# A change to a kernel

A Trainium2 kernel in raw Bass. Each change is traced through the code before it is run; then its result is given, and at the end why.

## The inputs

From the reference program:

~~~python
D_MODEL = 1024
BATCH = 1
SEQ = 256
DEPTH = 1
HEAD_DIM = 64
DIL_GROUPS = ((128, 1), (512, 4), (2048, 16))
A_HEADS_PER_GROUP = 4
A_HEADS = A_HEADS_PER_GROUP * len(DIL_GROUPS)
A_OUT = A_HEADS_PER_GROUP * HEAD_DIM
B_HEADS = 4
B_V_DIM = 2 * HEAD_DIM
B_OUT = B_HEADS * B_V_DIM
C_HEADS = 4
C_OUT = C_HEADS * HEAD_DIM
IDX_HEADS = 8
IDX_DIM = 64
TOPK_MAX = 256
D_FF = 2816
NUM_BUCKETS = 32
MAX_DISTANCE = 2048
BIAS_HEADS = A_HEADS + B_HEADS + C_HEADS
Q_BLOCK = 128
RMS_EPS = 1e-6
A_QKV_COLS = 3 * A_HEADS * HEAD_DIM
B_QK_COLS = 4 * B_HEADS * HEAD_DIM
B_V_COLS = B_HEADS * B_V_DIM
C_COLS = C_HEADS * HEAD_DIM + 2 * HEAD_DIM
IDX_COLS = IDX_HEADS * IDX_DIM + IDX_DIM + IDX_HEADS
GATE_COLS = 3 * D_MODEL
N_IN = A_QKV_COLS + B_QK_COLS + B_V_COLS + C_COLS + IDX_COLS + GATE_COLS
CTX_LEN = 256
GRID_W = 64
HY_WIDTH = 512
HY_BANDS = 16
HY_EMB = 2 * HY_BANDS + 1
HY_FILTER_ORDER = 64
HY_DECAY_TARGET = 1e-2
HY_DECAY_SHORT = 0.3
HY_DECAY_LONG = 1.5
def setup_inputs(seed=0):
    out = dict(first_inputs(seed))
    for name, value in second_inputs(seed + 1).items():
        if name != "x":
            out[name + "_2"] = value
    return out
def setup_inputs(seed=0):
    import zlib
    import numpy as np
    out = dict(_drawn_inputs(seed))
    spreads = {}
    factors = {'diff_lambda': 3.464,
     'hy_conv_b_2': 3.187,
     'hy_ffn_b1_2': 4.201,
     'hy_ffn_b2_2': 2.736,
     'hy_freq_2': 7.518,
     'rw_ln_b_2': 7.163}
    for name, (base, spread) in spreads.items():
        noise = np.random.default_rng([zlib.crc32(name.encode()), seed]).standard_normal(out[name].shape)
        drawn = base * np.exp(spread * noise) if base else spread * noise
        out[name] = jnp.asarray(drawn.astype(out[name].dtype))
    for name, factor in factors.items():
        out[name] = (out[name] * factor).astype(out[name].dtype)
    return out
~~~

## The kernel

This version passes the check below. Parts that the changes do not touch are left out, as marked.

~~~python
import math
from contextlib import ExitStack
import concourse.bass as bass
import numpy as np
from concourse import mybir
P = 128
T = 256
TT = T // P
D = 1024
KC = D // P
D_FF = 2816
FC = D_FF // P
HD = 64
# ... lines 14 to 25 left out
RW_WIDTH = 512
# ... lines 27 to 41 left out
        self.src, self.first = [], {}
    def mark(self, name):
        self.first[name] = len(self.src)
# ... lines 45 to 78 left out
class Chain:
    def __init__(self, eng, sem):
        self.eng, self.sem, self.n = eng, sem, 0
    def __call__(self, ins):
        self.n += 1
        ins.then_inc(self.sem, 1)
        self.eng.wait_ge(self.sem, self.n)
    def add(self, ins):
        self.n += 1
        ins.then_inc(self.sem, 1)
    def sync(self):
        self.eng.wait_ge(self.sem, self.n)
# ... lines 91 to 141 left out
    xn, ss, ps = g.xn, g.ss, g.ps
# ... lines 143 to 181 left out
        self.nc, self.g, self.S, self.src, self.xn, self.j = nc, g, S, src, xn, j
# ... lines 183 to 201 left out
        t, half = q // 2, q % 2
# ... lines 203 to 207 left out
        t, half = q // 2, q % 2
# ... lines 209 to 227 left out
    order = [(0, 0), (1, 0), (0, 1), (1, 1)]
    def __init__(self, nc, g, S, src, gain, pair, first):
        self.nc, self.g, self.S, self.src, self.gain, self.pair, self.first = nc, g, S, src, gain, pair, first
    def quarter(self, q, k):
        t, half = self.order[q]
# ... lines 233 to 236 left out
        for q, (t, half) in enumerate(self.order):
# ... lines 238 to 244 left out
        nc, g, S = self.nc, self.g, self.S
# ... lines 246 to 258 left out
        nc, g, S = self.nc, self.g, self.S
# ... lines 260 to 271 left out
def setup_phase(nc, g, I):
    with ExitStack() as ctx:
        S = Sems(nc, ctx, "setup")
        rows = ctx.enter_context(nc.sbuf_tensor("vec_rows", [P, 2, P], F32))
        buckets = ctx.enter_context(nc.sbuf_tensor("buckets", [NUM_BUCKETS, BIAS_HEADS + DIST], F32))
        dmask = ctx.enter_context(nc.sbuf_tensor("dist_mask", [BIAS_HEADS, DIST], F32))
        wide = ctx.enter_context(nc.sbuf_tensor("wide_rows", [12, T], F32))
        dbias = g.dist_bias
        lamv = ctx.enter_context(nc.sbuf_tensor("lam_rows", [P, 4 * HD + 8], F32))
# ... lines 281 to 327 left out
            nc.tensor.transpose(g.ps[:, 1, 0:NB], rows[0:NB, 1, :], g.ident[0:NB, 0:NB]).then_inc(S["cols"], 1)
# ... lines 329 to 352 left out
        S = Sems(nc, ctx, name)
# ... lines 354 to 359 left out
        xt, ps = g.xt2, g.ps
        first = g.stream.first[name]
# ... lines 362 to 365 left out
        tiles = list(range(first, down0 + pairs))
# ... lines 367 to 496 left out
        self.nc, self.g, self.S, self.pr, self.parts, self.i0, self.n = nc, g, S, pr, parts, i0, n
# ... lines 498 to 538 left out
QT_CHUNKS = ([(A_COL + P * i, "qk_gain", 0 if i < 6 else 1) for i in range(12)]
# ... lines 540 to 543 left out
def mixer_phase(nc, g):
    with ExitStack() as ctx:
        S = Sems(nc, ctx, "mix")
        def sb(name, shape):
            return ctx.enter_context(nc.sbuf_tensor(name, shape, F32))
        pr = sb("proj", [P, TT, N_IN])
        ps = g.ps
# ... lines 551 to 553 left out
        with ExitStack() as inner:
# ... lines 555 to 574 left out
            def _(act):
                entry.act(act)
                act.wait_ge(S1["rstd"], 1)
                def copy(k):
                    wait_used(g, act, in0 + k)
                    dst, src = copy_out(k)
                    for t in range(TT):
                        ins = nc.scalar.activation(dst[:, t], src[:, t], ACT.Copy, scale=g.ss[:, 6 + t:7 + t])
                    ins.then_inc(S1["copied"], 1)
# ... lines 584 to 591 left out
def mixer_attention(nc, g, pr, gate0, n_gates):
    with ExitStack() as ctx:
        S = Sems(nc, ctx, "att")
        def sb(name, shape):
            return ctx.enter_context(nc.sbuf_tensor(name, shape, F32))
        ps = g.ps
        qt = sb("qt", [P, len(QT_CHUNKS), T])
        hs = sb("head_sums", [P, TT, 48])
        parts = [ctx.enter_context(nc.sbuf_tensor(f"gate_{part}", [P, 2, WT // 4], F32R)) for part in ("whi", "wlo")]
        gates = Gates(nc, g, S, pr, parts, gate0, n_gates)
        with ExitStack() as inner:
# ... lines 603 to 618 left out
            order = plain + [i for i in range(len(QT_CHUNKS)) if i not in plain]
# ... lines 620 to 686 left out
                    nc.vector.tensor_copy(bias_pairs[:, n], ps[:, 4 + n % 3, :]).then_inc(S1["flipped"], 1)
# ... lines 688 to 736 left out
        S = Sems(nc, ctx, "idx")
        def sb(name, shape):
            return ctx.enter_context(nc.sbuf_tensor(name, shape, F32))
        relu = sb("relu", [P, 2, 2, T])
        wix = sb("wix", [P, TT, IDX_HEADS])
        ps = g.ps
# ... lines 743 to 800 left out
        ch(nc.vector.match_replace(out=wk, in_to_replace=top[:], in_values=src, imm_value=-3e38))
# ... lines 802 to 816 left out
def softmax_units(nc, g, pr, qt, score, keep, gates):
    with ExitStack() as ctx:
        S = Sems(nc, ctx, "sm")
        def sb(name, shape):
            return ctx.enter_context(nc.sbuf_tensor(name, shape, F32))
# ... lines 822 to 825 left out
        ps, o = g.ps, g.o
# ... lines 827 to 860 left out
        def _(pe):
# ... lines 862 to 886 left out
            def outputs(i):
# ... lines 888 to 891 left out
                for j in range(n_turn[u]):
                    for kt in range(t + 1):
# ... lines 894 to 898 left out
                        first = n == 0 if joint else kt == 0
# ... lines 900 to 1034 left out
def column_product(nc, g, pe, i, bank, entry=None):
# ... lines 1036 to 1051 left out
def turn_rows(nc, g, pe, S, src, dst_name, n, bank0=0):
    q = 0
    for t in range(TT):
        for half in range(n // 4):
# ... lines 1056 to 1062 left out
def turned_place(g, dst, q, n, bank0=0):
    t, half = q // (n // 4), q % (n // 4)
    return (dst[:, 4 * half:4 * half + 4, P * t:P * t + P],
            g.ps[:, bank0 + q % 2, :].rearrange("p (k n) -> p k n", k=4))
def turned_hi(nc, g, act, S, pair, dst_name, n, bank0=0):
# ... lines 1068 to 1070 left out
def turned_lo(nc, g, dve, S, pair, dst_name, n, bank0=0):
# ... lines 1072 to 1078 left out
        S = Sems(nc, ctx, "mo")
        def sb(name, shape):
            return ctx.enter_context(nc.sbuf_tensor(name, shape, F32))
        ps, o = g.ps, g.o
# ... lines 1083 to 1261 left out
def token_product(nc, g, pe, lhs, i0, n_tiles, k0=0):
# ... lines 1263 to 1279 left out
    def sb(name, shape):
        return ctx.enter_context(nc.sbuf_tensor(name, shape, F32))
    g.ps = ctx.enter_context(nc.psum_tensor("ps", [P, 8, 512], F32))
# ... lines 1283 to 1288 left out
    g.scale, g.shift = sb("scale", [P, 3, KC]), sb("shift", [P, 3, KC])
# ... lines 1290 to 1309 left out
def first_block(nc, g, I, ctx, dump=None):
    with ExitStack() as mine:
        def sb(name, shape):
            return mine.enter_context(nc.sbuf_tensor(name, shape, F32))
# ... lines 1314 to 1344 left out
CH = 32
NCH = T // CH
PAIRS = 4
# ... lines 1348 to 1369 left out
class Modulation:
# ... lines 1371 to 1373 left out
        def sb(nm, shape, scope=ctx):
            return scope.enter_context(nc.sbuf_tensor(f"{name}_{nm}", shape, F32))
        self.nc, self.g, self.I, self.S, self.ps = nc, g, I, S, g.ps
        n, self.of, self.step_of = 0, {}, {}
# ... lines 1378 to 1382 left out
        self.csil, self.rows = sb("csil", [P, KC, 32]), sb("mod_rows", [P, 2, 256])
# ... lines 1384 to 1391 left out
        self.sums = self.inorm[0:96].rearrange("r (j p) -> r j p", j=4)
# ... lines 1393 to 1398 left out
        I, S = self.I, self.S
# ... lines 1400 to 1420 left out
        S = self.S
# ... lines 1422 to 1437 left out
        S = self.S
# ... lines 1439 to 1441 left out
    def pe(self, pe, k):
        S, ps, mm_, fz = self.S, self.ps, self.nc.tensor.matmul, self.fz
# ... lines 1444 to 1545 left out
        S, nc, g = self.S, self.nc, self.g
# ... lines 1547 to 1550 left out
        S, nc = self.S, self.nc
# ... lines 1552 to 1570 left out
    def pool(self, pool):
        S, tt = self.S, self.nc.gpsimd.tensor_tensor
        ch = Chain(pool, S["pool"])
# ... lines 1574 to 1581 left out
        S, g, ps, v, arg, k2 = self.S, self.g, self.ps, self.nc.vector, self.arg, self.k2
# ... lines 1583 to 1616 left out
        S, g, v = self.S, self.g, self.nc.vector
# ... lines 1618 to 1637 left out
def feature_product(g, nc, pe, S, i0, n_chunks, x, banks=4, after={}):
# ... lines 1639 to 1658 left out
def mix_neighbours(v, ch, dst, src, own, prev, nxt, add=None):
# ... lines 1660 to 1669 left out
class UnitKeys:
    def __init__(self, nc, g, I, S, sb, keys, banks, squares=None):
        self.nc, self.g, self.I, self.S, self.keys, self.banks = nc, g, I, S, keys, banks
        self.squares, self.norm = squares or sb("key_squares", [P, PAIRS, T]), sb("key_norm", [RW_HEADS, 2, T])
        self.sum, self.back = sb("head_sum", [P, PAIRS * RW_HEADS]), sb("head_back", [RW_HEADS, RW_WIDTH])
    def load(self, sp):
        sp.dma_start(self.sum[:], self.I["k_headsum"]).then_inc(self.S["key_consts"], 16)
# ... lines 1677 to 1713 left out
def context_phase(nc, g, I, z):
    with ExitStack() as ctx:
        S = Sems(nc, ctx, "ctx")
        def sb(name, shape):
            return ctx.enter_context(nc.sbuf_tensor(name, shape, F32))
        raw, table = sb("ctx_raw", [P, 9, T]), sb("ctx_table", [P, 1])
# ... lines 1720 to 1723 left out
        tiles = range(i0, i0 + 5)
# ... lines 1725 to 1740 left out
        def _(act):
# ... lines 1742 to 1744 left out
            def copy_out(k):
                for n in range(2 * k, min(2 * k + 2, 9)):
                    wait_feature(g, act, S, i0, n, 8)
                    nc.scalar.copy(raw[:, n, :], g.ps[:, n % 4, 0:T]).then_inc(S["fcopied"], 1)
# ... lines 1749 to 1786 left out
def project_phase(nc, g, I, z, zh, yh):
    with ExitStack() as ctx:
        S = Sems(nc, ctx, "proj2")
        def sb(name, shape):
            return ctx.enter_context(nc.sbuf_tensor("pj_" + name, shape, F32))
        raw = sb("raw", [P, 4, T])
# ... lines 1793 to 1796 left out
        ps, hs = g.ps, g.hs
        i0 = g.stream.first["w_in_2"]
        nf, banks = HYC + RWC, 3
        tiles = range(i0, i0 + nf // 2)
# ... lines 1801 to 1811 left out
        def _(pe):
            mm_ = nc.tensor.matmul
# ... lines 1814 to 1853 left out
        def _(act):
            def copy_out(k):
                for n in (2 * k, 2 * k + 1):
# ... lines 1857 to 1859 left out
                    nc.scalar.copy(raw[:, n % 4, :], ps[:, n % banks, 0:T]).then_inc(S["fcopied"], 1)
                if k == 5:
                    act.wait_ge(S["zturn"], 1)
                    for t in range(TT):
                        nc.scalar.copy(zt[:, t], ps[:, 4 + t, :]).then_inc(S["zt"], 1)
# ... lines 1865 to 1874 left out
        def _(dve):
# ... lines 1876 to 1888 left out
            def multiply(h):
                cols = slice(T * h, T * h + T)
# ... lines 1891 to 1897 left out
                v.tensor_tensor(ys[:, 2:4, cols], ys[:, 2:4, cols], cross[:, 2:4], ALU.add).then_inc(S["ys"], 1)
# ... lines 1899 to 1925 left out
def recurrence_phase(nc, g, I, z, store, ctx_only, name):
    with ExitStack() as ctx:
        def sb(n, shape):
            return ctx.enter_context(nc.sbuf_tensor(f"{name}_{n}", shape, F32))
        ar, bk = sb("ar", [P, PAIRS, 2, T]), sb("bk", [P, PAIRS, 2, T])
        tok = sb("tok", [P, 3, TT, RW_WIDTH])
        pc = sb("pc", [P, PAIRS, NCH])
        part = {"tm": sb("tm", [P, NCH, PAIRS, HD]), "rm": sb("rm", [P, NCH, PAIRS, HD])}
        if not ctx_only:
            part |= {"g1": sb("g1", [P, PAIRS, T]), "g2": sb("g2", [P, TT, RW_HEADS, P])}
# ... lines 1936 to 1940 left out
def recurrence_inputs(nc, g, I, z, ar, bk, tok, pc, store, part, st, ctx_only, name, d):
    with ExitStack() as ctx:
        S = Sems(nc, ctx, name + "i")
        def sb(nm, shape):
            return ctx.enter_context(nc.sbuf_tensor(f"{name}i_{nm}", shape, F32))
# ... lines 1946 to 1949 left out
        ps, kk = g.ps, g.kk
        turn0 = 2 if d else 6
        before = States(nc, g, S, store, part, st, ctx_only, 0) if d else None
# ... lines 1953 to 1960 left out
        first, last = (CH - 1, 0) if d else (0, CH - 1)
# ... lines 1962 to 1992 left out
        def _(act):
# ... lines 1994 to 2003 left out
            nc.scalar.activation(grown[:], cum[:], ACT.Exp, scale=DECAY).then_inc(S["exp"], 1)
            nc.scalar.activation(shrunk[:], cum[:], ACT.Exp, scale=-DECAY).then_inc(S["exp"], 1)
            nc.scalar.activation(pc[:], chunked(cum[:])[:, :, :, last], ACT.Exp, scale=DECAY).then_inc(S["exp"], 1)
            q = 0
            for j in range(d, 4):
                for t in range(TT):
                    act.wait_ge(S["tokturn"], q + 1)
                    dst = store["v"][:, t, :] if j == 0 else tok[:, j - 1, t, :]
                    nc.scalar.copy(dst, ps[:, turn0 + q % 2, :]).then_inc(S["tokcopy"], 1)
# ... lines 2013 to 2032 left out
        def _(dve):
# ... lines 2034 to 2056 left out
            dve.wait_ge(S["exp"], 1)
            ch.add(v.tensor_copy(chunked(ar[:, :, 0, :])[:, :, :, first], chunked(kk[:])[:, :, :, first]))
            v.tensor_tensor(chunked(ar[:, :, 0, :])[:, :, :, later], chunked(kk[:])[:, :, :, later],
                            chunked(grown[:])[:, :, :, sooner], ALU.mult).then_inc(S["ready"], 1)
            move_state()
            dve.wait_ge(S["exp"], 2)
            ch.sync()
            v.tensor_tensor(bk[:, :, 0, :], rated[:], shrunk[:], ALU.mult).then_inc(S["bk"], 1)
            move_state()
            dve.wait_ge(S["keys"], 1)
            ch(v.tensor_tensor(bk[:, :, 1, :], keys[:], shrunk[:], ALU.mult))
            move_state()
            dve.wait_ge(S["exp"], 3)
            dve.wait_ge(S["ready"], 2)
            v.tensor_tensor(chunked(ebk[:, 1]), chunked(bk[:, :, 1, :]), pc[:].unsqueeze(3).to_broadcast([P, PAIRS, NCH, CH]),
                            ALU.mult).then_inc(S["ready"], 1)
            if not ctx_only:
                ch(v.tensor_tensor(ar[:, :, 1, :], r, grown[:], ALU.mult))
            if d and not ctx_only:
# ... lines 2076 to 2082 stand in the diff
            return ctx.enter_context(nc.sbuf_tensor(f"{name}c_{nm}", shape, F32))
        S = Sems(nc, ctx, name + "c")
        ps, v = g.ps, nc.vector
# ... lines 2086 to 2130 stand in the diff
            def by_chunks(out, hs, left, right):
# ... lines 2132 to 2146 stand in the diff
                                for e in range(2):
# ... lines 2148 to 2154 stand in the diff
                                        mm = mm_(out[:, 64:96], bb[:, 0], a[:, 0], start=True, stop=True)
                                    elif kind == 1:
                                        mm = mm_(out[:, 64:128], bb[:, 0], a[:, 0:2], start=True, stop=True)
# ... lines 2158 to 2352 stand in the diff
        self.nc, self.g, self.S, self.store, self.part, self.st, self.ctx_only, self.d = nc, g, S, store, part, st, ctx_only, d
        self.moves = NCH if ctx_only else NCH - 1
    def chunk(self, n):
        return NCH - 1 - n if self.d else n
    def pe_step(self, pe, n):
        nc, S, st, ps, part = self.nc, self.S, self.st, self.g.ps, self.part
        k = self.chunk(n)
        pe.wait_ge(S["state"], n + 1)
        if n < self.moves:
            for pr in range(PAIRS):
                for par in range(2):
                    lo = HD * par
                    o0 = 256 * (n % 2) + pr * HD
                    mm = nc.tensor.matmul(ps[lo:lo + HD, 6, o0:o0 + HD], part["tm"][lo:lo + HD, k, pr],
                                          st[lo:lo + HD, n, pr], start=True, stop=True)
            mm.then_inc(S["moved"], 1)
        if self.ctx_only:
            return
        t, c = k // 4, k % 4
        of_t, pr_of = (t, n) if n < PAIRS else (t, n - PAIRS)
        for par in range(2):
            h = 2 * pr_of + par
            nc.tensor.matmul(ps[:, par, 256 * of_t + HD * pr_of:256 * of_t + HD * pr_of + HD], part["g2"][:, of_t, 4 * (pr_of // 2) + 2 * par + pr_of % 2],
                             self.store["v"][:, of_t, HD * h:HD * h + HD], start=n == 0, stop=False, skip_group_check=True)
        for pr in range(PAIRS):
            for par in range(2):
                lo = HD * par
                mm = nc.tensor.matmul(ps[CH * c:CH * c + CH, par, 256 * t + HD * pr:256 * t + HD * pr + HD],
                                      part["g1"][lo:lo + HD, pr, CH * k:CH * k + CH], st[lo:lo + HD, n, pr],
# ... lines 2382 to 2389 left out
    def dve_step(self, dve, n):
        dve.wait_ge(self.S["moved"], n + 1)
        dst = self.store["carry"][:, self.d] if n == NCH - 1 else self.st[:, n + 1]
        o0 = 256 * (n % 2)
        self.nc.vector.tensor_tensor(dst, self.g.ps[:, 6, o0:o0 + 256].rearrange("p (c e) -> p c e", e=HD),
                                     self.part["rm"][:, self.chunk(n)], ALU.add).then_inc(self.S["state"], 1)
# ... lines 2396 to 2407 left out
        S = Sems(nc, ctx, name + "s")
# ... lines 2409 to 2433 left out
def merge_phase(nc, g, I, z, yh, store):
    with ExitStack() as ctx:
        S = Sems(nc, ctx, "mg")
        def sb(name, shape):
            return ctx.enter_context(nc.sbuf_tensor("mg_" + name, shape, F32))
# ... lines 2439 to 2448 left out
        ps, v = g.ps, nc.vector
# ... lines 2450 to 2476 left out
        def _(pe):
            mm_ = nc.tensor.matmul
# ... lines 2479 to 2528 left out
        def _(act):
# ... lines 2530 to 2542 left out
            nc.scalar.copy(g.xt2[0][:, 0:4], yh[:]).then_inc(S["yh_hi"], 1)
# ... lines 2544 to 2546 left out
            for t in range(TT):
                nc.scalar.copy(*branch_rows(0, t)).then_inc(S["yt_hi"], 1)
            split_hi(nc, g, act, out0 + 1)
            def hi(q):
                act.wait_ge(S["mt_turned"], q + 1)
                nc.scalar.copy(*turned_mixed(0, q)).then_inc(S["mt_hi"], 1)
# ... lines 2553 to 2657 left out
def router_phase(nc, g, I, xet, mt, aff):
    with ExitStack() as ctx:
        S = Sems(nc, ctx, "rt")
        def sb(name, shape):
            return ctx.enter_context(nc.sbuf_tensor("rt_" + name, shape, F32))
        rw, iota = sb("w", [P, KC, NE]), g.iota
        st, at = sb("st", [P, TT, 4]), sb("at", [NE, T])
# ... lines 2665 to 2669 left out
        ps, v = g.ps, nc.vector
        gain, shift = g.scale[:, 2, :], g.shift[:, 2, :]
        zero = g.xquarter[:].rearrange("p a n -> p (a n)")
# ... lines 2673 to 2681 left out
        def _(pe):
# ... lines 2683 to 2702 left out
            pe.wait_ge(S["slots"], 1)
# ... lines 2704 to 2717 left out
        def _(act):
            act.wait_ge(S["turned"], 1)
            for k in range(4, 8):
                ins = nc.scalar.activation(xt[:, k], ps[:, k // 2, T * (k % 2):T * (k % 2) + T], ACT.Identity,
                                           scale=gain[:, k:k + 1], bias=shift[:, k:k + 1])
# ... lines 2723 to 2728 left out
            for t in range(TT):
                nc.scalar.copy(xn_hi[:, t], g.xn[:, t]).then_inc(S["xn_hi"], 1)
        @block.gpsimd
        def _(pool):
            nc.gpsimd.memset(zero, 0.0).then_inc(S["zeroed"], 1)
# ... lines 2734 to 2738 left out
        def _(dve):
# ... lines 2740 to 2753 left out
            v.tensor_tensor(aff[:], aff[:], st[:, :, 3:4].to_broadcast([P, TT, NE]), ALU.mult).then_inc(S["aff"], 1)
# ... lines 2755 to 2758 left out
            v.tensor_tensor(sel[:, 0], sel[:, 0], sel[:, 2], ALU.mult).then_inc(S["slots"], 1)
# ... lines 2760 to 2762 left out
            for t in range(TT):
                v.tensor_tensor(pick[:, t], mt[:, t].unsqueeze(2).to_broadcast([P, NE, CAP]),
                                iota[:].unsqueeze(1).to_broadcast([P, NE, CAP]), ALU.is_equal).then_inc(S["pick"], 1)
# ... lines 2766 to 2769 left out
def expert_phase(nc, g, I, xet, mt, aff, out_dram):
    with ExitStack() as ctx:
        S = Sems(nc, ctx, "ex")
        def sb(name, shape):
            return ctx.enter_context(nc.sbuf_tensor("ex_" + name, shape, F32))
# ... lines 2775 to 2781 left out
        ps, v = g.ps, nc.vector
# ... lines 2783 to 2788 left out
        def _(sp):
            for n in range(EX_LATE, NE * TPE, 2):
# ... lines 2791 to 2793 left out
                if n == ER:
                    sp.dma_start(post[:], g.post_dram[0:1, 1].to_broadcast([P, D])).then_inc(S["post"], 16)
# ... lines 2796 to 2800 left out
        def _(pe):
            mm_ = nc.tensor.matmul
            def expert(e):
# ... lines 2804 to 2819 left out
                for c in range(4):
                    cols = hid[:].rearrange("s (p h) -> s h p", h=4)[:, c, :]
# ... lines 2822 to 2861 left out
        def _(dve):
# ... lines 2863 to 2883 left out
            for t in range(TT):
# ... lines 2885 to 2888 left out
                bank = ps[:, 2 * t:2 * t + 2, :].rearrange("p b n -> p (b n)")
                ch(v.scalar_tensor_tensor(tmp[:, t], bank, ss[:, 4 + t:5 + t], post[:], ALU.mult, ALU.mult))
                v.tensor_tensor(g.x[:, t], g.x[:, t], tmp[:, t], ALU.add).then_inc(S["done"], 1)
def second_block(nc, g, I, out_dram, dump=None):
    with ExitStack() as ctx:
        def sb(name, shape):
            return ctx.enter_context(nc.sbuf_tensor(name, shape, F32))
# ... lines 2896 to 2936 left out
def constants_2():
# ... lines 2938 to 2942 left out
    blk16 = i // 16 == j // 16
    masks = []
# ... lines 2945 to 2949 left out
    blkmask = p[:, None] // CH == p[None, :] // CH
# ... lines 2951 to 2984 left out
    g.I = I
# ... lines 2986 to 2999 left out
    arrays, I = {}, {}
# ... lines 3001 to 3003 left out
        I[name] = nc.dram_tensor(f"in_{name}", a.shape, mybir.dt.from_np(a.dtype), kind="ExternalInput").ap()
    for name, a in (constants() | constants_2()).items():
        arrays[name] = a
        I[name] = nc.dram_tensor(name, a.shape, mybir.dt.from_np(a.dtype), kind="ExternalInput").ap()
# ... lines 3008 to 3011 left out
~~~

## The check

Each version is built for the chip and then run in the instruction-level simulator with its race detector on. The run must end, and the outputs must be finite and agree with the reference within bounds. A version can fail by a data race, a semaphore race, a deadlock, NaN or inf, wrong values, a read of memory that it has not written, or a refusal by the build. The simulator fills memory that was never written with NaN and refuses most reads of bytes that still belong to an earlier tile.

## Change 1, to the kernel above

~~~diff
--- before.py
+++ after.py
@@ -2076,7 +2076,7 @@
                 before.dve_outputs(dve)
             if not ctx_only:
                 dve.wait_ge(S["keys_kept"], 1)
-CHUNK_ROUNDS = 10
+CHUNK_ROUNDS = 11
 def recurrence_chunks(nc, g, ar, bk, tok, pc, store, part, ctx_only, name, d):
     with ExitStack() as ctx:
         def sb(nm, shape):
@@ -2086,45 +2086,57 @@
         tm, rm, vtok = part["tm"], part["rm"], store["v"]
         n_raw = 96 if ctx_only else 160
         wide = HD if ctx_only else HD + CH
-        raw = sb("raw", [P, 2, 4, 5 * CH])
-        off = sb("off", [P, 2, 4, CH])
-        spread = sb("spread", [P, 2, 2, 4, P])
-        factor = sb("factor", [P, 2, 4, CH])
-        flipped = sb("flipped", [P, 2, 3, 4, CH])
-        addend, two = sb("addend", [P, 2, 2, 4, CH]), sb("two", [P, 2, 2, 4, CH])
-        yt3 = sb("yt3", [P, 2, 4, CH])
-        f1, coupled, ftil = (sb(nm, [P, 2, 4, wide]) for nm in ("f1", "coupled", "ftil"))
-        km = coupled[:, :, :, 0:HD]
-        g2c = None if ctx_only else sb("g2c", [P, 2, 4, CH])
+        its = [(t, h4) for t in range(TT) for h4 in range(2)]
+        NQ = len(its)
+        raw = sb("raw", [P, NQ, 4, 5 * CH])
+        off = sb("off", [P, NQ, 4, CH])
+        both = sb("both", [P, NQ, 8 * P])
+        front = sb("front", [P, NQ, 12 * CH])
+        pair = sb("pair", [P, NQ, 2, 4, CH])
         eye = g.pat[:, 0:CH]
-        its = [(t, h4) for t in range(TT) for h4 in range(2)]
-        by_dve = [3, 2, 2, 2, 1, 0, 0, 1, 1 if ctx_only else 2, 1 if ctx_only else 2]
+        RAW, SPREAD, FLIPPED, TWO, LOW3, FTIL, KM = 1, 2, 4, 6, 7, 8, 9
+        G2 = KM if ctx_only else KM + 1
+        KEPT, HIGH, YT3, FACTOR, F1, COUPLED, RM = 2, 3, 6, 7, 8, 9, 10
         block = ctx.enter_context(nc.Block(no_gpsimd_drain=True))
+        def by_heads(x):
+            return x.rearrange("p (h n) -> p h n", h=4)
+        def spread(q):
+            return both[:, q].rearrange("p (k h n) -> p k h n", k=2, h=4)
+        def factor(q):
+            return by_heads(both[:, q, 0:P])
+        def coupled(q):
+            return by_heads(both[:, q, P:P + 4 * wide])
+        def ftil(q):
+            return by_heads(both[:, q, 4 * P:4 * P + 4 * wide])
+        def flipped(q):
+            return front[:, q].rearrange("p (k c j) -> p k c j", k=3, c=4)
+        def f1(q):
+            return by_heads(front[:, q, 0:4 * wide])
+        def yt3(q):
+            return pair[:, q, 0]
+        def g2c(q):
+            return pair[:, q, 1]
         def order():
-            for it in range(0, len(its), 2):
-                for r in range(CHUNK_ROUNDS):
-                    for j in range(2):
-                        yield its[it + j], r, it + j
+            for r in range(CHUNK_ROUNDS):
+                for q in range(len(its)):
+                    yield q, r
         def group(i):
             return slice(CH * i, CH * i + CH)
-        def evacuated(n, r):
-            return (n // 2) * sum(by_dve) + sum(by_dve[:r])
         def head_columns(h4, hs):
             h = 4 * h4 + 2 * (hs % 2) + hs // 2
             return slice(HD * h, HD * h + HD)
-        def bank(h4, r):
-            return 4 * h4 + 3 - r % 2
-        def spread_mask(x, n):
-            return x.rearrange("p (c j) -> p c j", c=4).unsqueeze(1).to_broadcast([P, n, 4, CH])
-        def spread_places(s, r):
+        def bank(q, r):
+            return ps[:, 2 * q + (r + 1) % 2, :]
+        def own(q):
+            return ps[:, 2 * q:2 * q + 2, :].rearrange("p e (k n) -> p (e k) n", k=2)
+        def moved(q):
+            return ps[:, 2 * q:2 * q + 2, :].rearrange("p b (c n) -> p (b c) n", c=2)
+        def slots(q, r):
+            return by_heads(bank(q, r)[:, 0:4 * wide])
+        def spread_places(q, r):
             first, k0, n = {1: (0, 0, 8), 2: (P, 0, 8), 3: (P, 1, 4)}[r]
-            return (ps[:, bank(s, r), first:first + CH * n].rearrange("p (m j) -> p m j", j=CH),
-                    spread[:, s].rearrange("p k m (c j) -> p (k m) c j", c=4)[:, 4 * k0:4 * k0 + n])
-        def spread_low(s, r):
-            packed, places = spread_places(s, r)
-            n, rows = packed.shape[1], slice(0, HD)
-            mask = g.blkmask[rows, 0:HD].rearrange("p (c j) -> p c j", c=2).unsqueeze(1).to_broadcast([HD, n, 2, CH])
-            return v.tensor_tensor(places[rows, :, 0:2], packed[rows].unsqueeze(2).to_broadcast([HD, n, 2, CH]), mask, ALU.mult)
+            return (bank(q, r)[:, first:first + CH * n].rearrange("p (m j) -> p m j", j=CH),
+                    both[:, q].rearrange("p (m c j) -> p m c j", m=8, c=4)[:, 4 * k0:4 * k0 + n])
         @block.tensor
         def _(pe):
             mm_ = nc.tensor.matmul
@@ -2132,15 +2144,10 @@
                 for c in range(4):
                     mm = mm_(out[group(c), wide * hs:wide * hs + wide], left[group(c)], right[group(c)], start=True, stop=True)
                 return mm
-            for (t, h4), r, n in order():
-                s, out = h4, ps[:, bank(h4, r), :]
-                if r or n >= 2:
-                    pe.wait_ge(S[f"evacuated{h4}"], evacuated(n, r))
-                if 1 <= r <= 4:
-                    pe.wait_ge(S[f"spread_high{h4}"], 4 * (n // 2) + r)
+            for q, r in order():
+                (t, h4), out = its[q], bank(q, r)
+                by_dve, by_act = S[f"by_dve{q}"], S[f"by_act{q}"]
                 if r == 0:
-                    if n >= 2:
-                        pe.wait_ge(S[f"rm_copied{h4}"], n // 2)
                     for k in range(2):
                         for kind in range(2 if ctx_only else 3):
                             for c in range(4):
@@ -2148,7 +2155,7 @@
                                     half, pr = slice(HD * e, HD * e + HD), 2 * h4 + k
                                     tok_c = slice(P * t + CH * c, P * t + CH * c + CH)
                                     a, bb = ar[half, pr, :, tok_c], bk[half, pr, :, tok_c]
-                                    out = ps[group(c), 4 * h4 + e, 256 * k:256 * k + n_raw]
+                                    out = ps[group(c), 2 * q + e, 256 * k:256 * k + n_raw]
                                     if kind == 0:
                                         mm = mm_(out[:, 0:64], a[:, 0], bb[:, 0:2], start=True, stop=True)
                                     elif ctx_only:
@@ -2158,195 +2165,196 @@
                                     else:
                                         mm = mm_(out[:, 128:160], bb[:, 1], a[:, 1], start=True, stop=True)
                 elif r == 1:
-                    a16, b16 = raw[:, s, :, 0:CH], raw[:, s, :, 2 * CH:3 * CH]
+                    pe.wait_ge(by_dve, SPREAD)
+                    pe.wait_ge(by_act, KEPT)
+                    a16, b16 = raw[:, q, :, 0:CH], raw[:, q, :, 2 * CH:3 * CH]
                     for hs in range(4):
-                        mm_(out[group(hs), 0:P], b16[:, hs], spread[:, s, 0, hs], start=True, stop=True)
+                        mm_(out[group(hs), 0:P], b16[:, hs], spread(q)[:, 0, hs], start=True, stop=True)
                     for hs in range(4):
-                        mm_(out[group(hs), P:2 * P], a16[:, hs], spread[:, s, 1, hs], start=True, stop=True)
+                        mm_(out[group(hs), P:2 * P], a16[:, hs], spread(q)[:, 1, hs], start=True, stop=True)
                     for hs in range(4):
-                        mm = mm_(out[group(hs), 2 * P:3 * P], eye, spread[:, s, 1, hs], start=True, stop=True)
+                        mm = mm_(out[group(hs), 2 * P:3 * P], eye, spread(q)[:, 1, hs], start=True, stop=True)
                 elif r == 2:
-                    a2, b2, yt1 = flipped[:, s, 0], flipped[:, s, 1], flipped[:, s, 2]
+                    pe.wait_ge(by_dve, FLIPPED)
+                    pe.wait_ge(by_act, HIGH + 0)
+                    a2, b2, yt1 = flipped(q)[:, 0], flipped(q)[:, 1], flipped(q)[:, 2]
                     for c in range(4):
-                        mm_(out[group(c), 0:P], yt1[:, c], spread[:, s, 0, c], start=True, stop=True)
+                        mm_(out[group(c), 0:P], yt1[:, c], spread(q)[:, 0, c], start=True, stop=True)
                     for c in range(4):
-                        mm_(out[group(c), P:2 * P], a2[:, c], spread[:, s, 1, c], start=True, stop=False)
+                        mm_(out[group(c), P:2 * P], a2[:, c], spread(q)[:, 1, c], start=True, stop=False)
                     for c in range(4):
                         mm_(out[group(c), P:2 * P], eye, g.ident[:], start=False, stop=True)
                     for c in range(4):
-                        mm = mm_(out[group(c), 2 * P:3 * P], b2[:, c], spread[:, s, 0, c], start=True, stop=True)
+                        mm = mm_(out[group(c), 2 * P:3 * P], b2[:, c], spread(q)[:, 0, c], start=True, stop=True)
                 elif r == 3:
-                    y2, b4 = two[:, s, 0], two[:, s, 1]
+                    pe.wait_ge(by_dve, TWO)
+                    pe.wait_ge(by_act, HIGH + 1)
+                    y2, b4 = pair[:, q, 0], pair[:, q, 1]
                     for hs in range(4):
-                        mm_(out[group(hs), 0:P], y2[:, hs], spread[:, s, 0, hs], start=True, stop=True)
+                        mm_(out[group(hs), 0:P], y2[:, hs], spread(q)[:, 0, hs], start=True, stop=True)
                     for hs in range(4):
-                        mm_(out[group(hs), P:2 * P], b4[:, hs], spread[:, s, 1, hs], start=True, stop=False)
+                        mm_(out[group(hs), P:2 * P], b4[:, hs], spread(q)[:, 1, hs], start=True, stop=False)
                     for hs in range(4):
                         mm = mm_(out[group(hs), P:2 * P], eye, g.ident[:], start=False, stop=True)
                 elif r == 4:
+                    pe.wait_ge(by_dve, LOW3)
+                    pe.wait_ge(by_act, YT3)
                     for c in range(4):
-                        mm = mm_(out[group(c), 0:P], yt3[:, s, c], spread[:, s, 1, c], start=True, stop=True)
+                        mm = mm_(out[group(c), 0:P], yt3(q)[:, c], spread(q)[:, 1, c], start=True, stop=True)
                 elif r == 5:
+                    pe.wait_ge(by_act, FACTOR)
                     if not ctx_only:
-                        pe.wait_ge(S[f"joined{h4}"], n // 2 + 1)
+                        pe.wait_ge(S["joined"], q + 1)
                     for hs in range(4):
-                        right = tok[:, 1, t, head_columns(h4, hs)] if ctx_only else f1[:, s, hs]
-                        mm = by_chunks(out, hs, factor[:, s, hs], right)
+                        right = tok[:, 1, t, head_columns(h4, hs)] if ctx_only else f1(q)[:, hs]
+                        mm = by_chunks(out, hs, factor(q)[:, hs], right)
                 elif r == 6:
-                    pe.wait_ge(S[f"f1_copied{h4}"], n // 2 + 1)
+                    pe.wait_ge(by_act, F1)
                     for hs in range(4):
-                        mm = by_chunks(out, hs, off[:, s, hs], f1[:, s, hs])
+                        mm = by_chunks(out, hs, off[:, q, hs], f1(q)[:, hs])
                 elif r == 7:
-                    pe.wait_ge(S[f"coupled{h4}"], n // 2 + 1)
+                    pe.wait_ge(by_act, COUPLED)
                     for hs in range(4):
-                        mm = by_chunks(out, hs, factor[:, s, hs], coupled[:, s, hs])
+                        mm = by_chunks(out, hs, factor(q)[:, hs], coupled(q)[:, hs])
                 elif r == 8:
+                    pe.wait_ge(by_dve, FTIL)
                     for hs in range(4):
-                        mm = by_chunks(out, hs, raw[:, s, hs, CH:2 * CH], ftil[:, s, hs])
+                        mm = by_chunks(out, hs, raw[:, q, hs, CH:2 * CH], ftil(q)[:, hs])
+                elif r == 9:
+                    pe.wait_ge(by_dve, KM)
+                    for k in range(2):
+                        for c in range(4):
+                            for e in range(2):
+                                hs, rows, half = 2 * e + k, group(c), slice(HD * e, HD * e + HD)
+                                o0 = P * c + HD * k
+                                mm = mm_(out[half, o0:o0 + HD], coupled(q)[rows, hs, 0:HD], vtok[rows, t, head_columns(h4, hs)],
+                                         start=True, stop=True)
                 else:
+                    pe.wait_ge(by_dve, G2)
+                    pe.wait_ge(by_act, RM)
                     for k in range(2):
-                        for moved in (True, False):
-                            for c in range(4):
-                                for e in range(2):
-                                    hs, rows, half = 2 * e + k, group(c), slice(HD * e, HD * e + HD)
-                                    cols, out = head_columns(h4, hs), ps[half, 4 * h4 + c, :]
-                                    if moved:
-                                        mm = mm_(out[:, 96 * k:96 * k + wide], tok[rows, 0, t, cols], ftil[rows, s, hs], start=True, stop=True)
-                                    else:
-                                        mm = mm_(out[:, 192 + HD * k:192 + HD * k + HD], km[rows, s, hs], vtok[rows, t, cols],
-                                                 start=True, stop=True)
-                mm.then_inc(S[f"pe{h4}"], 1)
+                        for c in range(4):
+                            for e in range(2):
+                                hs, rows, half = 2 * e + k, group(c), slice(HD * e, HD * e + HD)
+                                mm = mm_(moved(q)[half, c, 96 * k:96 * k + wide], tok[rows, 0, t, head_columns(h4, hs)], ftil(q)[rows, hs],
+                                         start=True, stop=True)
+                mm.then_inc(S[f"pe{q}"], 1)
             if not ctx_only:
-                pe.wait_ge(S["g2_spread"], len(its))
-        def slots(h4, r):
-            return ps[:, bank(h4, r), 0:4 * wide].rearrange("p (h n) -> p h n", h=4)
+                pe.wait_ge(S["g2_spread"], NQ)
         @block.scalar
         def _(act):
-            for (t, h4), r, n in order():
-                if r in (4, 7, 8):
+            nc.scalar.activation(pair[:, :, 1], eye.unsqueeze(1).unsqueeze(1).to_broadcast([P, NQ, 4, CH]), ACT.Copy, scale=-1.0
+                                 ).then_inc(S["minus"], 1)
+            over, edge = (slice(0, 16), 0) if d else (slice(16, CH), CH - 1)
+            for q, r in order():
+                (t, h4), done = its[q], S[f"by_act{q}"]
+                if r in (7, 8, 10):
                     continue
-                b, s = 4 * h4, h4
+                act.wait_ge(S[f"pe{q}"], r + 1)
                 if r == 0:
-                    act.wait_ge(S["zeros"], 1)
-                    act.wait_ge(S[f"evacuated{h4}"], evacuated(n, 0) + 1)
+                    act.wait_ge(S["zeros"], q + 1)
+                    act.wait_ge(S[f"by_dve{q}"], RAW)
                     for c in range(4):
-                        ins = nc.scalar.copy(spread[group(c), s, 1, :, group(c)], raw[group(c), s, :, 2 * CH:3 * CH])
-                    ins.then_inc(S[f"spread_high{h4}"], 1)
-                    continue
-                if r < 4:
-                    packed, places = spread_places(s, r)
-                    act.wait_ge(S[f"pe{h4}"], CHUNK_ROUNDS * (n // 2) + r + 1)
+                        ins = nc.scalar.copy(spread(q)[group(c), 1, :, group(c)], raw[group(c), q, :, 2 * CH:3 * CH])
+                    ins.then_inc(done, 1)
+                    act.wait_ge(S[f"by_dve{q}"], SPREAD)
+                    ins = nc.scalar.activation(off[:, q, :, over], own(q)[:, :, over], ACT.Copy,
+                                               scale=g.masks[:, d, 160 + edge:161 + edge])
+                elif r <= 3:
+                    packed, places = spread_places(q, r)
                     for c in (2, 3):
                         ins = nc.scalar.copy(places[group(c), :, c], packed[group(c)])
-                    ins.then_inc(S[f"spread_high{h4}"], 1)
-                    continue
-                if r == 5:
-                    act.wait_ge(S[f"pe{h4}"], CHUNK_ROUNDS * (n // 2) + 6)
-                    nc.scalar.copy(f1[:, s], slots(h4, r)).then_inc(S[f"f1_copied{h4}"], 1)
+                    if r == 3:
+                        ins.then_inc(done, 1)
+                        act.wait_ge(S[f"by_dve{q}"], LOW3)
+                        ins = nc.scalar.copy(yt3(q).rearrange("p c j -> p (c j)"), bank(q, r)[:, 0:P])
+                elif r == 4:
+                    ins = nc.scalar.copy(both[:, q, 0:P], bank(q, r)[:, 0:P])
+                elif r == 5:
+                    ins = nc.scalar.copy(front[:, q, 0:4 * wide], bank(q, r)[:, 0:4 * wide])
                 elif r == 6:
-                    act.wait_ge(S[f"pe{h4}"], CHUNK_ROUNDS * (n // 2) + 7)
-                    nc.scalar.copy(coupled[:, s], slots(h4, r)).then_inc(S[f"coupled{h4}"], 1)
+                    ins = nc.scalar.copy(both[:, q, P:P + 4 * wide], bank(q, r)[:, 0:4 * wide])
                 else:
-                    act.wait_ge(S[f"evacuated{h4}"], evacuated(n + 2, 0))
-                    nc.scalar.copy(rm[:, 4 * t:4 * t + 4, 2 * h4:2 * h4 + 2],
-                                   ps[:, b:b + 4, 192:320].rearrange("p c (k e) -> p c k e", k=2)).then_inc(S[f"rm_copied{h4}"], 1)
-            act.wait_ge(S["rm_copied0"], 2)
-            act.wait_ge(S["rm_copied1"], 2)
+                    ins = nc.scalar.copy(rm[:, 4 * t:4 * t + 4, 2 * h4:2 * h4 + 2],
+                                         bank(q, r).rearrange("p (c k e) -> p c k e", c=4, k=2))
+                ins.then_inc(done, 1)
         @block.gpsimd
         def _(pool):
-            tt, copy = nc.gpsimd.tensor_tensor, nc.gpsimd.tensor_copy
-            def expand(n):
-                t, s = its[n]
-                pool.wait_ge(S[f"evacuated{s}"], evacuated(n, 1))
-                tt(addend[:, s, 0], raw[:, s, :, 0:CH], eye.unsqueeze(1).to_broadcast([P, 4, CH]), ALU.add
-                   ).then_inc(S[f"expanded{s}"], 1)
-                if not ctx_only:
-                    if n >= 2:
-                        pool.wait_ge(S[f"evacuated{s}"], evacuated(n - 2, 8))
-                    kt = tok[:, 1, t, 256 * s:256 * s + 256].rearrange("p (k e n) -> p e k n", k=2, e=2)
-                    copy(f1[:, s, :, 0:HD].rearrange("p (e k) n -> p e k n", e=2), kt)
-                    copy(f1[:, s, :, HD:wide], raw[:, s, :, 96:128]).then_inc(S[f"joined{s}"], 1)
-            def expand_g2(n):
-                t, h4 = its[n]
-                pool.wait_ge(S[f"evacuated{h4}"], evacuated(n, 9))
-                for hs in range(4):
-                    ins = tt(part["g2"][:, t, 4 * h4 + hs].rearrange("p (c j) -> p c j", c=4), g2c[:, h4, hs].unsqueeze(1).to_broadcast([P, 4, CH]),
-                             g.blkmask[:].rearrange("p (c j) -> p c j", c=4), ALU.mult)
-                ins.then_inc(S["g2_spread"], 1)
-            nc.gpsimd.memset(spread[:, :, 1], 0.0).then_inc(S["zeros"], 1)
-            expand(0)
-            expand(1)
+            tt, copy, zero = nc.gpsimd.tensor_tensor, nc.gpsimd.tensor_copy, nc.gpsimd.memset
+            for q in range(NQ):
+                zero(off[:, q], 0.0)
+                zero(both[:, q, 4 * P:8 * P], 0.0).then_inc(S["zeros"], 1)
+            for q in range(NQ):
+                pool.wait_ge(S[f"by_dve{q}"], RAW)
+                tt(pair[:, q, 0], raw[:, q, :, 0:CH], eye.unsqueeze(1).to_broadcast([P, 4, CH]), ALU.add
+                   ).then_inc(S["expanded"], 1)
+            if not ctx_only:
+                for q, (t, h4) in enumerate(its):
+                    pool.wait_ge(S[f"pe{q}"], 3)
+                    kt = tok[:, 1, t, 256 * h4:256 * h4 + 256].rearrange("p (k e n) -> p e k n", k=2, e=2)
+                    copy(f1(q)[:, :, 0:HD].rearrange("p (e k) n -> p e k n", e=2), kt)
+                    copy(f1(q)[:, :, HD:wide], raw[:, q, :, 96:128]).then_inc(S["joined"], 1)
             for pr in range(PAIRS):
                 tt(tm[:, :, pr], g.ident2[:].unsqueeze(1).to_broadcast([P, NCH, HD]),
                    pc[:, pr].unsqueeze(2).to_broadcast([P, NCH, HD]), ALU.mult).then_inc(S["diagonal"], 1)
             if not ctx_only:
-                expand_g2(0)
-                expand_g2(1)
-            expand(2)
-            expand(3)
-            if not ctx_only:
-                expand_g2(2)
-                expand_g2(3)
+                for q, (t, h4) in enumerate(its):
+                    pool.wait_ge(S[f"by_dve{q}"], G2)
+                    tt(part["g2"][:, t, 4 * h4:4 * h4 + 4].rearrange("p h (c j) -> p h c j", c=4),
+                       g2c(q).unsqueeze(2).to_broadcast([P, 4, 4, CH]),
+                       g.blkmask[:].rearrange("p (c j) -> p c j", c=4).unsqueeze(1).to_broadcast([P, 4, 4, CH]),
+                       ALU.mult).then_inc(S["g2_spread"], 1)
         @block.vector
         def _(dve):
-            ch = Chain(dve, S["dve"])
-            for s in range(2):
-                ch(v.tensor_scalar(addend[:, s, 1], eye.unsqueeze(1).to_broadcast([P, 4, CH]), -1.0, None, ALU.mult))
-            for (t, h4), r, n in order():
-                b, s = 4 * h4, h4
-                if not by_dve[r]:
+            def spread_low(q, r):
+                packed, places = spread_places(q, r)
+                n, rows = packed.shape[1], slice(0, HD)
+                mask = g.blkmask[rows, 0:HD].rearrange("p (c j) -> p c j", c=2).unsqueeze(1).to_broadcast([HD, n, 2, CH])
+                return v.tensor_tensor(places[rows, :, 0:2], packed[rows].unsqueeze(2).to_broadcast([HD, n, 2, CH]), mask, ALU.mult)
+            for q, r in order():
+                (t, h4), done = its[q], S[f"by_dve{q}"]
+                if r in (4, 5, 6, 9):
                     continue
-                dve.wait_ge(S[f"pe{h4}"], CHUNK_ROUNDS * (n // 2) + r + 1)
-                done = S[f"evacuated{h4}"]
-                flat = ps[:, bank(h4, r), :]
+                dve.wait_ge(S[f"pe{q}"], r + 1)
                 if r == 0:
-                    own = ps[:, b:b + 2, :].rearrange("p e (k n) -> p (e k) n", k=2)
-                    v.tensor_tensor(raw[:, s, :, 0:n_raw], own[:, :, 0:n_raw], g.masks[:, d, 0:n_raw].unsqueeze(1).to_broadcast([P, 4, n_raw]),
+                    v.tensor_tensor(raw[:, q, :, 0:n_raw], own(q)[:, :, 0:n_raw], g.masks[:, d, 0:n_raw].unsqueeze(1).to_broadcast([P, 4, n_raw]),
                                     ALU.mult).then_inc(done, 1)
-                    v.tensor_tensor(spread[:, s, 0].rearrange("p h (c j) -> p h c j", c=4),
-                                    own[:, :, 0:CH].unsqueeze(2).to_broadcast([P, 4, 4, CH]),
-                                    spread_mask(g.blk16[:, d], 4), ALU.mult).then_inc(done, 1)
-                    ins = v.tensor_tensor(off[:, s], own[:, :, 0:CH], g.masks[:, d, 160:192].unsqueeze(1).to_broadcast([P, 4, CH]), ALU.mult)
+                    ins = v.tensor_tensor(spread(q)[:, 0].rearrange("p h (c j) -> p h c j", c=4),
+                                          own(q)[:, :, 0:CH].unsqueeze(2).to_broadcast([P, 4, 4, CH]),
+                                          g.blk16[:, d].rearrange("p (c j) -> p c j", c=4).unsqueeze(1).to_broadcast([P, 4, 4, CH]), ALU.mult)
                 elif r == 1:
-                    spread_low(s, r).then_inc(done, 1)
-                    dve.wait_ge(S[f"spread_high{h4}"], 4 * (n // 2) + 2)
-                    ins = v.tensor_tensor(flipped[:, s], flat[:, 0:3 * P].rearrange("p (k c j) -> p k c j", k=3, c=4),
+                    spread_low(q, r).then_inc(done, 1)
+                    dve.wait_ge(S[f"by_act{q}"], HIGH)
+                    ins = v.tensor_tensor(flipped(q), bank(q, r)[:, 0:3 * P].rearrange("p (k c j) -> p k c j", k=3, c=4),
                                           g.pat[:, 64:160].rearrange("p (k j) -> p k j", k=3).unsqueeze(2).to_broadcast([P, 3, 4, CH]), ALU.add)
                 elif r == 2:
-                    dve.wait_ge(S[f"expanded{h4}"], n // 2 + 1)
-                    spread_low(s, r).then_inc(done, 1)
-                    dve.wait_ge(S[f"spread_high{h4}"], 4 * (n // 2) + 3)
-                    ins = v.tensor_tensor(two[:, s].rearrange("p k h j -> p (k h j)"), flat[:, 0:2 * P],
-                                          addend[:, s].rearrange("p k h j -> p (k h j)"), ALU.add)
+                    spread_low(q, r).then_inc(done, 1)
+                    dve.wait_ge(S[f"by_act{q}"], HIGH + 1)
+                    dve.wait_ge(S["expanded"], q + 1)
+                    dve.wait_ge(S["minus"], 1)
+                    flat = pair[:, q].rearrange("p k h j -> p (k h j)")
+                    ins = v.tensor_tensor(flat, bank(q, r)[:, 0:2 * P], flat, ALU.add)
                 elif r == 3:
-                    spread_low(s, r).then_inc(done, 1)
-                    dve.wait_ge(S[f"spread_high{h4}"], 4 * (n // 2) + 4)
-                    ins = v.tensor_copy(yt3[:, s].rearrange("p c j -> p (c j)"), flat[:, 0:P])
-                elif r == 4:
-                    ins = v.tensor_copy(factor[:, s].rearrange("p h j -> p (h j)"), flat[:, 0:P])
+                    ins = spread_low(q, r)
                 elif r == 7:
-                    ins = v.tensor_tensor(ftil[:, s], slots(h4, r), f1[:, s], ALU.add)
+                    ins = v.tensor_tensor(ftil(q), slots(q, r), f1(q), ALU.add)
                 elif r == 8:
                     kt = tok[:, 2, t, 256 * h4:256 * h4 + 256].rearrange("p (k e n) -> p e k n", k=2, e=2)
-                    ins = v.tensor_tensor(km[:, s].rearrange("p (e k) n -> p e k n", e=2),
-                                          slots(h4, r)[:, :, 0:HD].rearrange("p (e k) n -> p e k n", e=2), kt, ALU.add)
+                    ins = v.tensor_tensor(coupled(q)[:, :, 0:HD].rearrange("p (e k) n -> p e k n", e=2),
+                                          slots(q, r)[:, :, 0:HD].rearrange("p (e k) n -> p e k n", e=2), kt, ALU.add)
                     if not ctx_only:
                         ins.then_inc(done, 1)
-                        if n >= 2:
-                            dve.wait_ge(S["g2_spread"], n - 1)
-                        ins = v.tensor_tensor(g2c[:, s], slots(h4, r)[:, :, HD:wide], raw[:, s, :, 128:160], ALU.add)
+                        ins = v.tensor_tensor(g2c(q), slots(q, r)[:, :, HD:wide], raw[:, q, :, 128:160], ALU.add)
                 else:
-                    if n < 2:
-                        dve.wait_ge(S["diagonal"], PAIRS)
+                    dve.wait_ge(S["diagonal"], PAIRS)
                     part_tm = tm[:, 4 * t:4 * t + 4, 2 * h4:2 * h4 + 2]
-                    out = ps[:, b:b + 4, 0:192].rearrange("p c (k n) -> p c k n", k=2)
+                    out = moved(q)[:, :, 0:192].rearrange("p c (k n) -> p c k n", k=2)
                     ins = v.tensor_tensor(part_tm, out[:, :, :, 0:HD], part_tm, ALU.add)
                     if not ctx_only:
-                        ins.then_inc(done, 1)
-                        own = slice(P * t, P * t + P)
-                        ins = v.tensor_tensor(part["g1"][:, 2 * h4:2 * h4 + 2, own].rearrange("p k (c j) -> p k c j", c=4),
-                                              ps[:, b:b + 4, 0:192].rearrange("p c (k n) -> p k c n", k=2)[:, :, :, HD:wide],
-                                              ar[:, 2 * h4:2 * h4 + 2, 1, own].rearrange("p k (c j) -> p k c j", c=4), ALU.add)
+                        own_t = slice(P * t, P * t + P)
+                        ins = v.tensor_tensor(part["g1"][:, 2 * h4:2 * h4 + 2, own_t].rearrange("p k (c j) -> p k c j", c=4),
+                                              out.rearrange("p c k n -> p k c n")[:, :, :, HD:wide],
+                                              ar[:, 2 * h4:2 * h4 + 2, 1, own_t].rearrange("p k (c j) -> p k c j", c=4), ALU.add)
                 ins.then_inc(done, 1)
 class States:
     def __init__(self, nc, g, S, store, part, st, ctx_only, d):
~~~

### Trace

1. Hunks in order.
 - `CHUNK_ROUNDS` goes from 10 to 11, because the old last round is split into r=9 and r=10.
 - Buffers go from two slots `s` to four `q`. `both` holds spread, factor, coupled and ftil; `front` holds flipped and f1; `pair` holds addend, two, yt3 and g2c.
 - `bank(q, r)` is now 2q+(r+1)%2, and `own` and `moved` span banks 2q and 2q+1.
 - Semaphores become `by_dve{q}`, `by_act{q}`, `pe{q}`, `expanded`, `minus`, `joined`, `zeros` and `g2_spread`.
 - PE waits are restated with the new constants.
 - ACT now builds `off`, `yt3`, `factor` and the -eye constant.
 - Pool zeroes `off` and the upper half of `both`, and expands g2 in one instruction per q.
 - DVE loses `off`, `factor` and `yt3`.

2. `by_act` count. r=0 gives 1 (spread high) and 2 (off, KEPT=2). r=1 gives 3 (HIGH), r=2 gives 4 (HIGH+1), r=3 gives 5 and 6 (YT3=6). r=4 gives 7 (FACTOR), r=5 gives 8 (F1), r=6 gives 9 (COUPLED), r=9 gives 10 (RM). All agree.

3. `by_dve` count. r=0 gives 1 (RAW) and 2 (SPREAD), r=1 gives 3 and 4 (FLIPPED), r=2 gives 5 and 6 (TWO), r=3 gives 7 (LOW3). r=7 gives 8 (FTIL), r=8 gives 9 (KM) and, with outputs, 10 (G2). With `ctx_only`, G2=KM=9. At r=10 only the last DVE add increments, and nothing printed waits on it. These agree.

4. Can the order stall? For q=0, PE r=0 has no wait, and DVE then gives RAW. Pool runs all four zero pairs before any wait, so `zeros` reaches 4. ACT issues `minus` first, then waits `pe0>=1`, `zeros>=1`, RAW and SPREAD. Pool's `expanded` needs only RAW of each q, which PE r=0 feeds. `joined` needs `pe{q}>=3`, and PE r=5 comes later. `diagonal` follows on Pool, and DVE needs it only at r=10. G2 comes before r=10, so `g2_spread` reaches 4. No cycle.

5. PSUM. r=0 writes 2q and 2q+1; r=1 writes 2q after SPREAD and KEPT, so all three readers of r=0 have ended. r=2 writes 2q+1, r=3 writes 2q after TWO and HIGH+1, r=4 writes 2q+1 after LOW3. r=5 waits FACTOR=7, which is past YT3, so bank 2q is free. r=8 writes 2q+1, whose r=6 reader is COUPLED=9. r=9 writes 2q while DVE may still read g2 from 2q+1, which is another bank. r=10 writes both after G2 and RM. ACT and DVE share a bank only with rows 64:128 against 0:64, and the Trainium skill says that different quadrants of one bank may be accessed at once. Elsewhere a wait separates them (HIGH, HIGH+1, LOW3, SPREAD).

6. Aliases.
 - `factor` covers columns 0:128 of spread 0, last read by PE r=3; ACT writes it after `pe>=5`.
 - `coupled` covers 128:512, written after `pe>=7`.
 - `ftil` starts at 512, over spread 1, last read at r=4; DVE writes it after `pe>=8`.
 - `f1` replaces flipped after `pe>=3`, and r=2 is flipped's only reader.
 - `yt3` replaces y2 after `pe>=4`, and `g2c` replaces b4 after `pe>=9`.
 - km overwrites `coupled` after `pe>=9`, past its r=7 read.
 Every overlay follows its last reader.

7. Space. The new buffers take 10240+2048+16384+6144+4096 = 38912 bytes per partition. The old ones took 33792 with outputs. The growth is 5120 bytes, and the total cannot be formed from the printed lines.

8. Operands. Pool touches SBUF only. Each DVE add takes one PSUM input. r=9 places k at P*c+HD*k, and ACT reads `p (c k e)` with the same strides. r=10 places c in 256-wide halves and k at 96*k, up to 192. These fit.

9. `off` is the block where the arithmetic itself changed. The old line multiplied `own[:, :, 0:CH]` by all 32 columns of `g.masks[:, d, 160:192]`. The new line multiplies only columns `over`, by one per-partition number `scale=g.masks[:, d, 160 + edge:161 + edge]`, with `over, edge = (slice(0, 16), 0) if d else (slice(16, CH), CH - 1)`; the rest stays at Pool's zero. Question: do those columns hold the off block for each d?

10. Orientation of `own[:, :, 0:CH]`. It comes from `mm_(out[:, 0:64], a[:, 0], bb[:, 0:2], ...)`. A matmul computes lhsT.T @ rhs, so partitions are tokens t of `a` and columns are tokens s of `bb[:, 0]`.

11. Direction for d=0. `first, last = (CH - 1, 0) if d else (0, CH - 1)`, so token 0 is first. `ar` at `first` is `kk` without decay, while the others take `grown` at `sooner`. `bk[:, :, 0]` is `rated` times `shrunk` at its own token. So `a` at t reads what earlier tokens s<t wrote. `chunk(n)` returns n for d=0, and carries run forward too. The useful part of this matrix is s<t: the strictly lower triangle in (row t, column s).

12. Therefore the part outside the 16-blocks is, for d=0, rows 16:32 by columns 0:16. For d=1 it is rows 0:16 by columns 16:32. The change fills columns 16:32 for d=0 and 0:16 for d=1: the opposite halves.

13. Could the use transpose it back? `by_chunks(out, hs, off[:, q, hs], f1(q)[:, hs])` passes `off` as lhsT, giving off.T @ f1, as before. `f1` is first factor.T applied to a right side whose `raw` 96:128 has rows b, columns the second `a`. That is the solve with the transposed matrix, for which off.T must be upper for d=0 and off lower. The use confirms step 11.

14. Value of the scale. The mask lines 2945 to 2949 are left out. The old code passed with that mask on the same matrix, so it must keep the causal block. For d=0, column 31 of a strictly causal mask has no row t>31 and is zero on every partition. The scale is zero, columns 16:32 become zero, and columns 0:16 stay zero. For d=1, column 0 likewise has no earlier row. `off` is zero in both directions.

15. Consequence. At r=6 off.T @ f1 is zero, so `coupled` is zero, r=7 gives zero and `ftil` equals `f1`. The coupling between the two 16-token halves of each chunk is lost. `tm`, `rm`, `g1` and `g2` all use it or km built from it. Nothing becomes NaN or unwritten.

16. Ranking. Steps 2 to 6 leave no stall, race or stale read, and the space total is open. The certain fault is `over` and `edge`, taken from the wrong half for each direction, on every schedule. The one reservation is that the mask values themselves are not printed. The forecast is finite outputs that differ from the reference.

Verdict before the run: it gives wrong values (chance of passing: 22 in 100).

### Result

The version failed with a data race.

~~~text
PsumBankConflict: PSUM bank conflict (core 0): PE WRITE(ps) and the earlier PE WRITE(ps) both use PSUM bank 0, partitions 0-31, and nothing orders them: the earlier instruction is PE instruction #5722 and engine PE is only synchronized with PE instructions through #5673. PSUM collision: two Tensor Engine matmuls from different row tiles (stationary operands at SBUF partitions 0 and 32, tiling mode 32x64) write the same PSUM bank quadrant (partitions 0-63 and 0-63) without ordering. The PE array runs different row tiles of one tiling mode concurrently; on trn2 this is NRT error 1004 (PSUM_COLLISION) at 4 or more fp32 columns per matmul and silently wrong sums at 1-2 columns.
Prior Instruction I-9633 :  PE Matmult wait:S[rc0c_by_dve0]>=9 out=[dt.float32@ps_set:[[4096, 64], [1, 64]]] in=[dt.float32@vtok_set:[[1024, 32], [1, 64]], dt.float32@rc0c_both_set+128:[[4096, 32], [1, 64]]] start_tensor_calc=True stop_tensor_calc=True tile_size=(32, 64) tile_position=(0, 0) 
Current Instruction I-9635 :  PE Matmult out=[dt.float32@ps_set+128:[[4096, 64], [1, 64]]] in=[dt.float32@vtok_set+32768:[[1024, 32], [1, 64]], dt.float32@rc0c_both_set+131200:[[4096, 32], [1, 64]]] start_tensor_calc=True stop_tensor_calc=True tile_size=(32, 64) tile_position=(32, 0) 
~~~

## Trying a fix

Both writes are round r=9 of q=0. I-9633 has c=0, row tile 0; I-9635 has c=1, row tile 32 and output offset 128, which is P*c. The change sends every `o0 = P * c + HD * k` to `bank(q, r)`, bank 0 here, where the old code gave each c its own bank. Nothing waits between them. Round 10 repeats the slip: `moved(q)` puts c=0,1 in one bank and c=2,3 in the other. With two banks per q, PE must wait for one row tile before the next enters its bank; c goes outermost so that few waits suffice. `by_chunks` is safe, since each c writes its own quadrant. Separately, steps 12 and 14 hold: `over` picks the empty half. Each half therefore takes its own mask column, likely constant within the half.

~~~diff
--- before.py
+++ after.py
@@ -2141,4 +2141,5 @@
         def _(pe):
             mm_ = nc.tensor.matmul
+            tiles = Chain(pe, S["tiles"])
             def by_chunks(out, hs, left, right):
                 for c in range(4):
@@ -2223,6 +2224,6 @@
                 elif r == 9:
                     pe.wait_ge(by_dve, KM)
-                    for k in range(2):
-                        for c in range(4):
+                    for c in range(4):
+                        for k in range(2):
                             for e in range(2):
                                 hs, rows, half = 2 * e + k, group(c), slice(HD * e, HD * e + HD)
@@ -2230,13 +2231,17 @@
                                 mm = mm_(out[half, o0:o0 + HD], coupled(q)[rows, hs, 0:HD], vtok[rows, t, head_columns(h4, hs)],
                                          start=True, stop=True)
+                        if c < 3:
+                            tiles(mm)
                 else:
                     pe.wait_ge(by_dve, G2)
                     pe.wait_ge(by_act, RM)
-                    for k in range(2):
-                        for c in range(4):
+                    for c in (0, 2, 1, 3):
+                        for k in range(2):
                             for e in range(2):
                                 hs, rows, half = 2 * e + k, group(c), slice(HD * e, HD * e + HD)
                                 mm = mm_(moved(q)[half, c, 96 * k:96 * k + wide], tok[rows, 0, t, head_columns(h4, hs)], ftil(q)[rows, hs],
                                          start=True, stop=True)
+                        if c == 2:
+                            tiles(mm)
                 mm.then_inc(S[f"pe{q}"], 1)
             if not ctx_only:
@@ -2246,5 +2251,4 @@
             nc.scalar.activation(pair[:, :, 1], eye.unsqueeze(1).unsqueeze(1).to_broadcast([P, NQ, 4, CH]), ACT.Copy, scale=-1.0
                                  ).then_inc(S["minus"], 1)
-            over, edge = (slice(0, 16), 0) if d else (slice(16, CH), CH - 1)
             for q, r in order():
                 (t, h4), done = its[q], S[f"by_act{q}"]
@@ -2259,6 +2263,7 @@
                     ins.then_inc(done, 1)
                     act.wait_ge(S[f"by_dve{q}"], SPREAD)
-                    ins = nc.scalar.activation(off[:, q, :, over], own(q)[:, :, over], ACT.Copy,
-                                               scale=g.masks[:, d, 160 + edge:161 + edge])
+                    for over, edge in ((slice(0, 16), 0), (slice(16, CH), CH - 1)):
+                        ins = nc.scalar.activation(off[:, q, :, over], own(q)[:, :, over], ACT.Copy,
+                                                   scale=g.masks[:, d, 160 + edge:161 + edge])
                 elif r <= 3:
                     packed, places = spread_places(q, r)
~~~

Each row tile now enters a bank only after the previous one there has completed, in rounds 9 and 10 alike. The waits are on PE's own increments, so no cycle arises, and the counts of `pe{q}` and `by_act{q}` stay. The writes to `off` reproduce the old product if the mask is constant over each half. One more semaphore is needed. What remains is a fault that the collision hid, in a left-out phase or in a later round; passing is likelier than not. Chance of passing: 77 in 100.

The patched version passed the check.

The run bears out the collision and its cure: waits now stand between row tiles in rounds 9 and 10, and the patched version was not run on a chip. Round 9 now runs the four row tiles of one `q` one after another. No run tested the `off` hunk alone, and it guesses at the left-out mask lines, that each half's columns are equal. It writes all of `off`, so `zero(off[:, q], 0.0)` is now superfluous.

## Why change 1 failed

Different row tiles must not write one PSUM bank and quadrant concurrently. The rule comes from the message and from the Trainium skill's page "PSUM — Partial Sum Buffer". That page measured error 1004 at four or more fp32 columns; these writes have 64, so by that measurement a chip would raise the error too.

The former kernel used `ps[half, 4 * h4 + c, :]`, one bank per row tile.

For `off`, a per-partition scale can stand in for a mask only over columns where the mask is constant, and the columns written must include the half that the mask keeps.

The trace in hindsight. Step 5 went wrong. It tested "r=9 writes 2q" and "r=10 writes both after G2 and RM" only against ACT and DVE readers, as if PE writes needed no check against each other. Step 8 then checked the offsets for fit alone, and step 16 said that no race was left. The removed line `ps[half, 4 * h4 + c, :]` beside `bank(q, r)` showed the lost separation: `rows = group(c)` gives four row tiles.

Steps 9 to 14 name a second fault by argument from the code. The patched version scales both halves of `off`, so it passes whichever half the mask keeps and does not decide between them. The wrong values were not seen in a run, since the race is met first. The counts in steps 2 and 3 and the sums in step 7 hold on recount.

To carry over. When a change repacks matmul outputs into fewer PSUM banks, list for each bank and quadrant the start partitions of the stationary operands; two different row tiles of one tiling mode writing there need a wait or an explicit drain between them or separate banks or quadrants.
